# A change to a kernel

A Trainium2 kernel in raw Bass. Each change is traced through the code before it is run; then its result is given, and at the end why.

## The inputs

From the reference program:

~~~python
D_MODEL = 1024
BATCH = 1
SEQ = 512
DEPTH = 2
GRID_W = 64
CTX_LEN = 256
N_MIXERS = 3
DN_ALPHA = (2 * DEPTH) ** 0.25
DN_BETA = (8 * DEPTH) ** -0.25
LN_EPS = 1e-5
RK_HEAD = 64
RK_HEADS = D_MODEL // RK_HEAD
RK_DECAY_LORA = 64
RK_ICLR_LORA = 64
RK_GATE_LORA = 128
RK_DECAY_SCALE = math.exp(-0.5)
RK_GN_EPS = 64e-5
POOL_WINDOWS = (2, 4, 8, 16)
POOL_GROUP = D_MODEL // len(POOL_WINDOWS)
GDN_HEAD = 128
GDN_HEADS = D_MODEL // GDN_HEAD
GDN_CONV = 4
GDN_CHUNK = 64
GDN_NORM_EPS = 1e-6
GDN_IN = 4 * D_MODEL + 4 * GDN_HEADS
D_FF = 2816
N_EXPERTS = 8
TOP_K = 2
D_FF_EXPERT = 1408
N_RWKV_LAYERS = len(range(0, DEPTH, N_MIXERS))
N_POOL_LAYERS = len(range(1, DEPTH, N_MIXERS))
N_GDN_LAYERS = len(range(2, DEPTH, N_MIXERS))
N_DENSE_LAYERS = len(range(0, DEPTH, 2))
N_MOE_LAYERS = len(range(1, DEPTH, 2))
DEPTH_2 = 1
HEAD_DIM = 64
MIX_WIDTH = D_MODEL
WIDTH_A = MIX_WIDTH // 2
WIDTH_B = MIX_WIDTH - WIDTH_A
N_HEADS_A = WIDTH_A // HEAD_DIM
CONV_WIDTH = 3
def setup_inputs(seed=0):
    out = dict(first_inputs(seed))
    for name, value in second_inputs(seed + 1).items():
        if name != "x":
            out[name + "_2"] = value
    return out
def setup_inputs(seed=0):
    import zlib
    import numpy as np
    out = dict(_drawn_inputs(seed))
    spreads = {}
    factors = {'ctx': 5.675,
     'c_ctx': 5.844,
     'rk_w1': 3.408,
     'rk_w2': 3.507,
     'rk_k_k': 6.218,
     'rk_lnx_g': 3.09,
     'rk_lnx_b': 8.0,
     'moe_router_b': 5.662,
     'norm1_g_2': 3.198,
     'q_norm_a_2': 8.0,
     'k_norm_a_2': 8.0,
     'q_norm_b_2': 8.0,
     'k_norm_b_2': 8.0,
     'lambda_q1_2': 3.799,
     'lambda_k1_2': 3.555,
     'lambda_q2_2': 4.277,
     'lambda_k2_2': 3.64,
     'conv_b_2': 5.056}
    for name, (base, spread) in spreads.items():
        noise = np.random.default_rng([zlib.crc32(name.encode()), seed]).standard_normal(out[name].shape)
        drawn = base * np.exp(spread * noise) if base else spread * noise
        out[name] = jnp.asarray(drawn.astype(out[name].dtype))
    for name, factor in factors.items():
        out[name] = (out[name] * factor).astype(out[name].dtype)
    return out
~~~

## The kernel

This version passes the check below. Parts that the changes do not touch are left out, as marked.

~~~python
from contextlib import ExitStack
import numpy as np
from concourse import mybir
from concourse.bass import AP, IndirectOffsetOnAxis, ds
F32 = mybir.dt.float32
I32 = mybir.dt.int32
F32R = mybir.dt.float32r
ALU = mybir.AluOpType
ACT = mybir.ActivationFunctionType
AX = mybir.AxisListType.X
P = 128
D = 1024
KT = D // P
SEQ = 512
CTX = 256
TOK = CTX + SEQ
# ... lines 17 to 20 left out
NE = 8
# ... lines 22 to 32 left out
GRID_W = 64
CH = 64
# ... lines 35 to 58 left out
    def __init__(self, sem, names, first=0):
        self.sem, self.names, self.next, self.first = sem, list(names), 0, first
        assert len(set(self.names)) == len(self.names)
    def at(self, name, it=0):
        return it * len(self.names) + self.names.index(name) + (1 + self.first)
# ... lines 64 to 67 left out
    def did(self, name):
        assert self.names[self.next % len(self.names)] == name, (name, self.names[self.next % len(self.names)])
        self.next += 1
        return self.sem, 1
class Ring:
    def __init__(self, nc, ctx):
# ... lines 74 to 79 left out
        self.split = [ctx.enter_context(nc.semaphore(f"w_split{s}")) for s in range(SLOTS)]
# ... lines 81 to 140 left out
        n, at, width = self.where(item)
        before = item - 2
# ... lines 143 to 151 left out
        n, at, width = self.where(item)
# ... lines 153 to 155 left out
    def up(self, pe, ps, n, hi, lo, entered=None):
# ... lines 157 to 193 left out
class Entry:
    def __init__(self, kernel, ctx, name, src, own, gamma, beta, layer, scale, shift, SQ, R, H, HH, HL):
        self.k, self.nc, self.src, self.own, self.SQ, self.R, self.H, self.HH, self.HL = kernel, kernel.nc, src, own, SQ, R, H, HH, HL
        self.gamma, self.beta, self.center = gamma, beta, beta is not None
        self.by, self.plus = (kernel.mod[:, layer, at:at + KT, 0] for at in (scale, shift))
        self.cols = kernel.sb(ctx, name + "_cols", 2, KT)
# ... lines 200 to 213 left out
        ps, src, SQ, mean = self.k.ps, self.src, self.SQ, self.k.con("mean")
# ... lines 215 to 229 left out
    def scalar(self, act, weights):
        S, dve_m, act_m = self.nc.scalar, self.dve_m, self.act_m
# ... lines 232 to 240 left out
        for k in range(KT):
            act.wait_ge(dve_m.sem, dve_m.at(f"n{k}"))
            S.activation(self.HH[:, k, :], self.own[:, k, :], ACT.Identity, bias=self.cols[:, 1, k:k + 1],
                         scale=self.cols[:, 0, k:k + 1]).then_inc(self.k.s_hi, 1)
            if k % 2:
                S.activation(self.H[:, k, :], self.own[:, k, :], ACT.Identity, bias=self.cols[:, 1, k:k + 1],
                             scale=self.cols[:, 0, k:k + 1]).then_inc(*act_m.did(f"h{k}"))
# ... lines 248 to 251 left out
    def vector(self, dve, weights):
        V, SQ, R, src, own, dve_m, act_m, ps = (self.nc.vector, self.SQ, self.R, self.src, self.own, self.dve_m, self.act_m, self.k.ps)
# ... lines 254 to 267 left out
        V.tensor_tensor(self.cols[:, 0, :], self.gamma, self.by, ALU.mult).then_inc(*dve_m.did("by"))
        if self.center:
            V.tensor_tensor(self.cols[:, 1, :], self.beta, self.by, ALU.mult).then_inc(*dve_m.did("scaled"))
            dve.wait_ge(dve_m.sem, dve_m.at("scaled"))
            V.tensor_tensor(self.cols[:, 1, :], self.cols[:, 1, :], self.plus, ALU.add).then_inc(*dve_m.did("plus"))
        else:
            V.tensor_copy(self.cols[:, 1, :], self.plus).then_inc(*dve_m.did("plus"))
# ... lines 275 to 287 left out
        for k in range(KT + 2):
            if k < KT:
                V.tensor_tensor(own[:, k, :], src[:, k, :], R[:, :], ALU.mult).then_inc(*dve_m.did(f"n{k}"))
# ... lines 291 to 309 left out
def project(pe, ring, ps, n, m_tiles, k_tiles, moving, width=BANK, between=None):
# ... lines 311 to 320 left out
class Kernel:
    def __init__(self, nc, A):
        self.nc, self.A = nc, A
        self.ctx = ExitStack()
        self.held = []
    def sb(self, ctx, name, *shape):
        return ctx.enter_context(self.nc.sbuf_tensor("sb_" + name, [P, *shape], F32))
# ... lines 328 to 337 left out
    def marks(self, name, names, first=0):
        return Marks(self.sem(name), names, first)
    def sem(self, name):
        sem = self.nc.alloc_semaphore(name=name)
# ... lines 342 to 359 left out
            self.cst = self.sb(ctx, "consts", KEPT)
# ... lines 361 to 363 left out
            self.ps = ctx.enter_context(nc.psum_tensor("ps", [P, 8, BANK], F32))
# ... lines 365 to 395 left out
    def opening(self, h, xx, xk, xv, xr, TW, TA, TG, s_wr):
        nc, A, ring, ps, mod = self.nc, self.A, self.ring, self.ps, self.mod
        S, V, G = nc.scalar, nc.vector, nc.gpsimd
        NR, NADA = KT // 2, 8
        R = SEQ // GRID_W
# ... lines 401 to 413 left out
        with ExitStack() as st:
            KV, row = self.sb(st, "kv", 2, 2, TOK), self.sb(st, "ada_row", 4, BANK)
            first = [ring.buf[s][:, 0:2048] for s in range(3)]
# ... lines 417 to 424 left out
            with nc.Block() as block:
                @block.sync
                def _(sp):
                    sp.dma_start(self.par[:, :], A["params"]).then_inc(s_par, 16)
                    for c in range(NADA):
                        sp.dma_start(first[c], A["w_ada"][c]).then_inc(s_in[c], 16)
                    sp.dma_start(self.cst[:, :], A["consts"][:, 0:KEPT]).then_inc(s_cst, 16)
                    sp.dma_start(h[:, :, 0:CTX], A["ctxT"]).then_inc(s_x, 16)
                    sp.dma_start(h[:, :, CTX:TOK], A["xT"]).then_inc(s_x, 16)
# ... lines 434 to 445 left out
                def _(pe):
# ... lines 447 to 474 left out
                    for i, (q, need, src) in enumerate((("w", "xw", xk), ("a", "xa", xv))):
                        for k in range(KT):
                            pe.wait_ge(dve_m.sem, dve_m.at(f"{need}{k}"))
                            lora(i, k, src, ((0, HALF), (HALF, TOK))).then_inc(*pe_m.did(f"{q}{k}"))
# ... lines 479 to 503 left out
                def _(act):
# ... lines 505 to 520 left out
                    for k in range(KT):
                        S.activation(xr[:, k, :], xx[:, k, CTX:TOK], ACT.Copy, scale=self.col("mu", 5 * 8 + k)).then_inc(s_gm, 1)
# ... lines 523 to 542 left out
                def _(pool):
# ... lines 544 to 554 left out
                    for k in range(4, KT):
                        to, back = (CTX + GRID_W, CTX) if k < 6 else (CTX, CTX + GRID_W)
                        n = SEQ - GRID_W
                        G.tensor_tensor(xx[:, k, to:to + n], h[:, k, back:back + n], h[:, k, to:to + n], ALU.subtract).then_inc(s_shp, 1)
# ... lines 559 to 569 left out
                def _(dve):
# ... lines 571 to 573 left out
                    V.tensor_tensor(mod[:, 0, 0:16, :], ps[:, 4, 0:32].rearrange("p (a b) -> p a b", b=2),
                                    self.col("adab", 0, 16).unsqueeze(2).broadcast_to([P, 16, 2]), ALU.add).then_inc(s_mod, 1)
# ... lines 576 to 586 left out
                    for k in range(4):
                        to, back = (slice(1, GRID_W), slice(0, GRID_W - 1)) if k < 2 else (slice(0, GRID_W - 1), slice(1, GRID_W))
# ... lines 589 to 596 left out
                    for name, mu, dst, free in (("xw", 1, xk, None), ("xa", 4, xv, None), ("xk", 2, xk, "w"), ("xv", 3, xv, "a")):
                        for k in range(KT):
# ... lines 599 to 603 left out
                            mix(mu, dst, k, 0).then_inc(*dve_m.did(f"{name}{k}"))
# ... lines 605 to 633 left out
                                                           op1=ALU.add).then_inc(s_acc, 1)
                    dve.wait_ge(s_mod, 4)
                    V.tensor_scalar(mod[:, 0, 32:40, 0], mod[:, 0, 32:40, 0], 1.0, None, ALU.add)
    def pairs(self, TW, TA, TG, YG, xr, s_wr):
# ... lines 638 to 645 stand in the diff
        def lat(n):
            return n >= CCH
        def chunk_at(n, d):
            if d == 0:
# ... lines 650 to 658 left out
        def front(g):
            p, q = divmod(g, QUADS)
            return p, [4 * q + i for i in range(4)]
        def quad(g):
            p, cur = front(g) if g < NG else (None, [])
            pp, prev = front(g - 1) if g else (None, [])
            out = []
            for i in range(4):
                out += [(p, f"score{n}") for n in cur[i:i + 1]]
                out += [(pp, f"akv{n}") for n in prev[i:i + 1]]
                out += [(p, f"trans{n}") for n in cur[i:i + 1]]
            out += [(p, f"first{n}") for n in cur]
# ... lines 671 to 674 left out
            for lev in range(LAST + 1):
                for head in "XT":
                    for n in cur:
                        out.append((p, f"{head}{lev}.{n}"))
                        if turns and (head == "X" or n % 4):
                            out.append(turns.pop(0))
                        if head == "T" and lev < LAST:
# ... lines 682 to 687 stand in the diff
            if x in ("Gkq", "Pw1", "Pa0", "Pa1", "Pnorm", "Pg"):
                for n in range(turn, turn + 1 + (x in ("Pnorm", "Pg"))):
                    plan.append(("receptance", 0, n))
                turn = n + 1
            plan.append(("feature", 0, x))
        for p in range(N):
            rec = [x for q in range(QUADS) for x in quad(QUADS * p + q)]
            cut = main.index("Gin1") + 1
            ready = [("feature", p + 1, x) for x in main] if p + 1 < N else []
# ... lines 697 to 704 left out
            first, turn, stop = 4, len(quad(QUADS * p)), len(rec) - 12
            done = [0, 0]
            for i, x in enumerate(rec):
                for at, (side, lo, hi) in enumerate(((early, first, turn), (after, turn, stop))):
                    due = len(side) * min(max(i - lo, 0), hi - lo) // (hi - lo)
                    plan += side[done[at]:due]
                    done[at] = due
                plan.append(("rec", *x))
        plan += [("rec", *x) for x in quad(NG)] + [("output", N - 1, x) for x in outs]
        fronts = [x for kind, p, x in plan if kind == "rec" and p == 0 and x.rstrip("0123456789.") in FRONT]
# ... lines 715 to 725 stand in the diff
        f_pe, f_act, f_dve, f_pool = (self.marks("feat_" + e, [x[1:] for x in feats if x[0] == c])
                                      for e, c in (("pe", "P"), ("act", "A"), ("dve", "D"), ("pool", "G")))
        o_pe, o_act, o_dve, o_pool = (self.marks("out_" + e, [x[1:] for x in outs if x[0] == c])
                                      for e, c in (("pe", "P"), ("act", "A"), ("dve", "D"), ("pool", "G")))
        s_scan, s_mask, s_omka, s_diag = self.sem("scan_in"), self.sem("masks_in"), self.sem("one_minus_ka"), self.sem("masks_with_diagonal")
        s_kw, s_v, s_r2 = ([self.sem(f"{q}_in{u}") for u in range(2)] for q in ("k_w", "v", "r"))
        s_r, s_re, s_rst = self.sem("r_summed"), self.sem("r_copied"), [self.sem(f"r_stored{i}") for i in range(4)]
        with ExitStack() as st:
            k2, r2, kq = self.sb(st, "k", 2, TOK), self.sb(st, "r", 2, SEQ), self.sb(st, "kq", TOK)
            kk, t1 = self.sb(st, "kk", TOK), self.sb(st, "t1", TOK)
            a, cs = self.sb(st, "a", 2, TOK), self.sb(st, "cs", 2, TOK)
            V2, BON, GT = self.sb(st, "v", 2, TOK), self.sb(st, "bon", 2, SEQ), self.sb(st, "g", 2, SEQ)
            SG, EX, PI = (self.sb(st, n, 2, 2, TOK) for n in ("sg", "ex", "Pi"))
# ... lines 739 to 751 stand in the diff
            def split(x):
                head = x.rstrip("0123456789.")
                rest = x[len(head):].split(".")
                return head, int(rest[-1]), int(rest[0])
            def place(p, n):
                return (QUADS * p + n // 4) % 2, n % 4
            def halves(x):
                return x.rearrange("p (a b) -> p a b", a=2)
            with nc.Block() as block:
                @block.sync
                def _(sp):
                    def block(name, hh, n):
                        return A["consts"][hh, CONST[name][0]:CONST[name][1]].rearrange("p (a n) -> p a n", n=P)[:, 0:n, hh]
                    def loads(p):
                        u, kv = p % 2, A["kv_rows"][p]
                        sp.dma_start(k2[:, u, :], kv[:, 0:TOK]).then_inc(s_kw[u], 16)
                        sp.dma_start(W2[:, u, :], A["w_pair"][p]).then_inc(s_kw[u], 16)
                        sp.dma_start(V2[:, u, :], kv[:, TOK:2 * TOK]).then_inc(s_v[u], 16)
# ... lines 770 to 773 left out
                    sp.dma_start(scan[:, :], A["consts"][:, CONST["scan"][0]:CONST["scan"][1]]).then_inc(s_scan, 16)
                    sp.wait_ge(s_r, 2)
                    sp.dma_start(ring.buf[2][:, 0:2 * KT * P], A["w_r"][3]).then_inc(s_wr[3], 16)
                    for hh in heads:
# ... lines 778 to 785 stand in the diff
                    for p in range(2, N):
                        sp.wait_ge(f_pool.sem, f_pool.at("coefin", p - 2))
                        sp.wait_ge(f_pe.sem, f_pe.at("g", p - 2))
                        sp.wait_ge(f_dve.sem, f_dve.at("bonus", p - 2))
                        sp.wait_ge(pe_f.sem, pe_f.at(f"trans{NCH - 1}", p - 2))
# ... lines 791 to 793 left out
                def _(pool):
                    def feature(x, p):
# ... lines 796 to 799 left out
                        def own(name):
# ... lines 801 to 806 left out
                        if x == "ex0":
                            pool.wait_ge(f_dve.sem, f_dve.at("scan0.2", p))
                            if p >= 2:
                                pool.wait_ge(pe_f.sem, pe_f.at(f"trans{NCH - 1}", p - 2))
# ... lines 811 to 867 left out
                    for kind, p, x in plan:
# ... lines 869 to 876 left out
                                output(x[1:], p).then_inc(*o_pool.did(x[1:]))
                            continue
                        head, n, lev = split(x)
                        s, i = place(p, n)
# ... lines 881 to 887 stand in the diff
                                            ALU.add).then_inc(*pool_f.did(f"I{n}"))
                            pool.wait_ge(pool_f.sem, pool_f.at(f"I{n}", p))
                            G.tensor_tensor(TB[:, s, i, :, 1, :], M, mT[:, :, :],
                                            ALU.mult).then_inc(*pool_f.did(f"firstT{n}"))
                @block.tensor
                def _(pe):
                    def feature(x, p):
# ... lines 895 to 898 left out
                        def both(lhsT, src):
                            for b in range(2):
                                last = pe.matmul(ps[:, 6 + b, 0:H6], lhsT, src[:, b * H6:(b + 1) * H6], start=True, stop=True)
                            return last
                        if x == "w0":
# ... lines 904 to 907 left out
                            return both(W[:, 0:P], TW)
# ... lines 909 to 943 left out
                    for kind, p, x in plan:
# ... lines 945 to 963 left out
                        head, n, lev = split(x)
                        if head in ("first", "turn"):
                            continue
                        s, i = place(p, n)
                        u = p % 2
                        M, tr, tb, at_, x2 = LK[:, s, i], TR[:, s, i], TB[:, s, i], AT[:, i], Xs[:, i]
                        FA, FB, FK, FR, v = EX[:, u], SG[:, u], PI[:, u], FR2[:, u], V2[:, u, :]
# ... lines 971 to 976 stand in the diff
                                pe.wait_ge(s_re, KT)
                            if n == CCH:
                                pe.wait_ge(f_pool.sem, f_pool.at("R", p))
                            if n >= 4:
                                pe.wait_ge(act_f.sem, act_f.at(f"t{LAST}.{n - 4}", p))
                            elif p:
                                pe.wait_ge(act_f.sem, act_f.at(f"t{LAST}.{n + 8}", p - 1))
                            for d in range(2):
                                for o, w in ((0, FB), (2, FK)):
                                    for half in range(1 + lat(n)):
                                        for hh in heads:
                                            to = 256 * d + (o + half) * CH
                                            src = FR[hh, d, chunk_at(n, d) - CTX:chunk_at(n, d) - CTX + CH] if half else FA[hh, d, at(d)]
                                            last = pe.matmul(ps[hh, i, to:to + CH], w[hh, d, at(d)], src, start=True, stop=True)
                        elif head == "trans":
                            if n == 0:
                                pe.wait_ge(s_v[u], 16 * (p // 2 + 1))
                            if n:
                                pe.wait_ge(act_f.sem, act_f.at(f"tr{n - 1}", p))
                            elif p:
                                pe.wait_ge(act_f.sem, act_f.at(f"tr{NCH - 1}", p - 1))
# ... lines 998 to 1001 left out
                            for d in range(2):
                                for o, src in enumerate((FA[:, d, at(d)], FK[:, d, at(d)], v[:, at(d)], FB[:, d, at(d)])):
                                    for hh in heads:
# ... lines 1005 to 1018 stand in the diff
                                pe.wait_ge(dve_f.sem, dve_f.at(f"turn{lev - 1}.{n}", p))
# ... lines 1020 to 1029 stand in the diff
                                pe.wait_ge(act_c.sem, act_c.at(f"akv{n - 1}", p))
                            elif n:
                                pe.wait_ge(dve_c.sem, dve_c.at(f"z{n - 1}", p))
                            elif p:
                                pe.wait_ge(act_c.sem, act_c.at(f"U{NCH - 1}", p - 1))
                            for d in range(2):
                                for hh in heads:
                                    pe.matmul(ps[hh, 5, d * CH:(d + 1) * CH], M[hh, d, 2, :], tr[hh, d, 2, :], start=True, stop=True)
                            for d in range(2):
                                for hh in heads:
                                    last = pe.matmul(ps[hh, 5, P + d * CH:P + (d + 1) * CH], tr[hh, d, 0, :], tb[hh, d, 1, :],
                                                     start=True, stop=True)
                        elif head == "U":
# ... lines 1043 to 1045 left out
                            for d in range(2):
                                to = 2 * P + d * CH
                                for hh in heads:
                                    last = pe.matmul(ps[hh, 5, to:to + CH], tb[hh, d, 1, :], at_[hh, 0, d, :], start=True, stop=(n == 0))
                                if n:
                                    for hh in heads:
                                        last = pe.matmul(ps[hh, 5, to:to + CH], at_[hh, 1, d, :], Zb[hh, n % 2, d, :],
                                                         start=False, stop=True)
                        elif head == "Z":
                            pe.wait_ge(act_c.sem, act_c.at(f"U{n}", p))
                            for d in range(2):
                                to = 3 * P + d * CH
# ... lines 1058 to 1064 left out
                        elif head == "Y":
                            pe.wait_ge(act_c.sem, act_c.at(f"U{n}", p))
                            if n < 8:
                                pe.wait_ge(act_f.sem, act_f.at(f"tr{(n | 3) + 4}", p))
                            elif p + 1 < N:
                                pe.wait_ge(act_f.sem, act_f.at(f"tr{(n | 3) - 8}", p + 1))
                            if n > CCH:
                                pe.wait_ge(act_c.sem, act_c.at(f"Y{n - 1}", p))
                            for d in range(2):
                                to = d * CH
# ... lines 1075 to 1081 left out
                        last.then_inc(*(pe_f if head in FRONT else pe_c).did(x))
                @block.scalar
                def _(act):
                    def feature(x, p):
# ... lines 1086 to 1088 left out
                        if x in ("w0", "w1", "a0", "a1"):
                            pe(x)
                            d = int(x[1])
                            if x == "w0" and p >= 2:
                                act.wait_ge(pe_f.sem, pe_f.at(f"trans{NCH - 1}", p - 2))
                            if x == "a0" and p:
                                act.wait_ge(f_pool.sem, f_pool.at("kds", p - 1))
                            dst = SG[:, u, d, :] if x[0] == "w" else a[:, d, :]
# ... lines 1097 to 1105 left out
                                act.wait_ge(f_pool.sem, f_pool.at("A", p - 1))
# ... lines 1107 to 1144 left out
                    for kind, p, x in plan:
# ... lines 1146 to 1160 left out
                            continue
                        head, n, lev = split(x)
                        s, i = place(p, n)
                        if head == "trans":
# ... lines 1165 to 1173 stand in the diff
                            S.activation(AT[:, i].rearrange("p a d n -> p (a d n)"), ps[:, 5, 0:256],
                                         ACT.Copy).then_inc(*act_c.did(x))
                        elif head == "U":
                            act.wait_ge(pe_c.sem, pe_c.at(x, p))
                            S.activation(Us[:, :, :].rearrange("p d n -> p (d n)"), ps[:, 5, 256:384], ACT.Copy,
                                         scale=-1.0).then_inc(*act_c.did(x))
                        elif head == "Y":
# ... lines 1181 to 1183 left out
                            to, step = chunk_at(n, 0) - CTX, SEQ + chunk_at(n, 1) - chunk_at(n, 0)
                            y = Y[:, 0, to:to + CH]
                            dst = AP(y.tensor, y.offset, [y.ap[0], (step, 2), (1, CH)])
                            S.activation(dst, ps[:, 4, 0:P].rearrange("p (d n) -> p d n", d=2),
                                         ACT.Copy).then_inc(*act_c.did(x))
                @block.vector
                def _(dve):
# ... lines 1191 to 1225 left out
                    for kind, p, x in plan:
# ... lines 1227 to 1235 left out
                            continue
                        head, n, lev = split(x)
                        s, i = place(p, n)
# ... lines 1239 to 1250 stand in the diff
                            V.tensor_tensor(LK[:, s, i, :, ::by, :], ps[:, i, :].rearrange("p (d o n) -> p d o n", d=2, o=4)[:, :, ::by, :],
                                            mC[:, :, ::by, :], ALU.mult).then_inc(*dve_f.did(f"LK{n}"))
                        elif head == "first":
# ... lines 1254 to 1265 stand in the diff
                            step = NCH + (chunk_at(n, 1) - chunk_at(n, 0)) // CH
                            V.tensor_tensor(Zb[:, (n + 1) % 2, :, :], ps[:, 5, 3 * P:4 * P].rearrange("p (d n) -> p d n", d=2),
                                            AP(end.tensor, end.offset, [end.ap[0], (step, 2), (0, CH)]),
                                            ALU.mult).then_inc(*dve_c.did(f"z{n}"))
    def residual(self, name, src, n, m_tiles, k_tiles, moving, layer, gate, alpha, load_x=None, parts=False):
        with ExitStack() as st:
            split = None
            if parts:
                split = Split(self.nc, st, self.ring, name, m_tiles * k_tiles * P)
                split.whole = [moving(k) for k in range(k_tiles)]
                split.x_hi, split.x_lo = (st.enter_context(self.nc.sbuf_tensor(f"sb_{name}_{q}", [P, k_tiles, SEQ], F32R))
# ... lines 1277 to 1283 left out
    def residual_block(self, name, src, n, m_tiles, k_tiles, moving, layer, gate, alpha, load_x, split):
        nc, ring, ps, X = self.nc, self.ring, self.ps, self.X
        T = X if alpha is None else self.T
        V = nc.vector
# ... lines 1288 to 1290 left out
        with nc.Block() as block:
            @block.sync
            def _(sp):
                if load_x is not None:
                    sp.dma_start(X[:, :, :], load_x).then_inc(s_x, 16)
# ... lines 1296 to 1304 left out
            def _(act):
# ... lines 1306 to 1311 left out
                if alpha is not None:
                    nc.scalar.activation(T[:, :, :], X[:, :, :], ACT.Copy, scale=alpha).then_inc(s_a, 1)
# ... lines 1314 to 1339 left out
    def norm(self, name, src, gamma, beta, layer, scale, shift, center=True):
        nc, ps, X, H, mod = self.nc, self.ps, self.X, self.H, self.mod
        V, S = nc.vector, nc.scalar
        tiles = range(KT)
# ... lines 1344 to 1350 left out
        with ExitStack() as st:
            SQ, R = self.sb(st, name + "sq", KT, SEQ), self.sb(st, name + "r", SEQ)
            gs = self.sb(st, name + "gs", KT)
            with nc.Block() as block:
# ... lines 1355 to 1390 left out
                def _(dve):
# ... lines 1392 to 1411 left out
                    for k in tiles:
                        dst = src if center else H
                        V.tensor_tensor(dst[:, k, :], src[:, k, :], R[:, :], ALU.mult).then_inc(*dve_m.did(f"n{k}"))
# ... lines 1415 to 1424 left out
    def ffn(self):
        nc, A, ring, ps, H, X, mod = self.nc, self.A, self.ring, self.ps, self.H, self.X, self.mod
        S, V = nc.scalar, nc.vector
# ... lines 1428 to 1434 left out
        with ExitStack() as st:
# ... lines 1436 to 1482 left out
            with nc.Block() as block:
# ... lines 1484 to 1518 left out
                def _(act):
                    enter.scalar(act, lambda: flow.leading(act, 0))
                    for s, trip, c in steps(FT):
# ... lines 1522 to 1524 left out
                        if c == 12:
                            act.wait_ge(enter.act_m.sem, enter.act_m.at(f"x{KT - 1}"))
                            S.activation(X[:, :, :], X[:, :, :], ACT.Copy, scale=ALPHA).then_inc(s_scaled, 1)
# ... lines 1528 to 1574 left out
        self.T = self.right(self.t, "t_again")
        self.norm("ln01", X, self.col("lng", 8, 8), self.col("lnb", 8, 8), 1, 8, 0)
    def pool(self):
        nc, ring, ps, X, T, H = self.nc, self.ring, self.ps, self.X, self.T, self.H
        V = nc.vector
        R, WIDE = SEQ // GRID_W, GRID_W + 2 * PADW
# ... lines 1581 to 1583 left out
        with ExitStack() as st:
            pads = [self.sb(st, f"pad{i}", KT, R, WIDE) for i in range(2)]
            gps = self.sb(st, "gps", KT)
            with nc.Block() as block:
# ... lines 1588 to 1591 left out
                def _(act):
                    nc.scalar.activation(T[:, :, :], X[:, :, :], ACT.Copy, scale=ALPHA).then_inc(s_a, 1)
# ... lines 1594 to 1657 left out
    def spread(self):
        nc, A, ps, H = self.nc, self.A, self.ps, self.H
        V, S = nc.vector, nc.scalar
# ... lines 1661 to 1669 left out
        with ExitStack() as st:
            L = self.sb(st, "logit", TT, NE)
            cmp, eq = self.sb(st, "cmp", TT, NE, NE), self.sb(st, "eqs", TT, NE, NE)
            rank, E, Z, mx, first, second, sel, row, tmp = (
# ... lines 1674 to 1676 left out
            rw, rb, low = self.sb(st, "rw", KT * NE), self.sb(st, "rb", NE), self.sb(st, "low", NE * NE)
            before, steps = self.sb(st, "before", P), self.sb(st, "steps", 4 + ITEMS)
# ... lines 1679 to 1681 left out
            with nc.Block() as block:
                @block.sync
                def _(sp):
                    sp.dma_start(rw[:, :], A["w_router"]).then_inc(s_w, 16)
                    sp.dma_start(rb[:, :], A["router_b"].broadcast_to([P, NE])).then_inc(s_w, 16)
                    sp.dma_start(low[:, :], A["tie_mask"].broadcast_to([P, NE * NE])).then_inc(s_w, 16)
                    sp.dma_start(before[:, :], A["before"]).then_inc(s_w, 16)
                    sp.dma_start(steps[:, :], A["steps"].broadcast_to([P, 4 + ITEMS])).then_inc(s_w, 16)
# ... lines 1690 to 1726 left out
                def _(dve):
# ... lines 1728 to 1731 left out
                    V.tensor_tensor(L[:, :, :], ps[:, 6, 0:TT * NE].rearrange("p (t e) -> p t e", e=NE),
                                    rb[:, :].unsqueeze(1).broadcast_to([P, TT, NE]), ALU.add).then_inc(*dve_m.did("lg"))
                    mine("lg")
                    other = L[:, :, :].unsqueeze(2).broadcast_to(full)
                    own = L[:, :, :].unsqueeze(3).broadcast_to(full)
                    V.tensor_tensor(cmp[:, :, :, :], other, own, ALU.is_gt).then_inc(*dve_m.did("gt"))
                    V.tensor_tensor(eq[:, :, :, :], other, own, ALU.is_equal).then_inc(*dve_m.did("eq"))
# ... lines 1739 to 1746 left out
                    V.tensor_scalar(first[:, :, :], rank[:, :, :], 0.5, None, ALU.is_lt).then_inc(*dve_m.did("first"))
                    V.tensor_scalar(sel[:, :, :], rank[:, :, :], 1.5, None, ALU.is_lt).then_inc(*dve_m.did("sel"))
                    mine("sel")
                    V.tensor_tensor(second[:, :, :], sel[:, :, :], first[:, :, :], ALU.subtract).then_inc(
# ... lines 1751 to 1762 left out
                    V.tensor_tensor(E[:, :, :], E[:, :, :], mx[:, :, 1:2].broadcast_to([P, TT, NE]), ALU.mult).then_inc(
                        *dve_m.did("gate"))
                    mine("gate")
                    V.tensor_tensor(tmp[:, :, :], E[:, :, :], first[:, :, :], ALU.mult).then_inc(*dve_m.did("ga0"))
# ... lines 1767 to 1775 left out
                    V.tensor_tensor(c4[:, :, :], cnt[:, :].unsqueeze(2).broadcast_to([P, NE, 4]),
                                    steps[:, 0:4].unsqueeze(1).broadcast_to([P, NE, 4]), ALU.is_gt).then_inc(
# ... lines 1778 to 1824 left out
        nc, A, ring, ps = self.nc, self.A, self.ring, self.ps
        V, S = nc.vector, nc.scalar
# ... lines 1827 to 2045 left out
    def collect(self):
        nc, A, ps, T, X = self.nc, self.A, self.ps, self.T, self.X
        V, S = nc.vector, nc.scalar
# ... lines 2049 to 2086 left out
    def attention(self):
        nc, A, ring, ps, X, T, H, mod = self.nc, self.A, self.ring, self.ps, self.X, self.T, self.H, self.mod
        V, S = nc.vector, nc.scalar
        with ExitStack() as st:
            NORM = self.before("qkv_squares", KT + 1, SEQ)
            QK = self.sb(st, "qk", 16, SEQ)
            VV = self.sb(st, "vv", 2, TT, BANK)
            lam = self.sb(st, "lamv", 8)
            self.qkv(QK, VV, lam, NORM)
            O = self.B0
# ... lines 2097 to 2105 left out
    def qkv(self, QK, VV, lam, NORM):
        nc, A, ring, ps, H = self.nc, self.A, self.ring, self.ps, self.H
        V, S = nc.vector, nc.scalar
# ... lines 2109 to 2119 left out
        self.T, self.B0 = self.right(self.t, "t_more"), self.right(self.b, "b0_more")
        with ExitStack() as st:
            SQ, R = H, self.sb(st, "qk_r", SEQ)
# ... lines 2123 to 2274 left out
    def heads(self, QK, VV, lam, O):
        nc, ps = self.nc, self.ps
        V, S, G = nc.vector, nc.scalar, nc.gpsimd
        GW = SEQ + (TT - 1) * P
        units = [(t, kind, q) for t in range(TT) for kind in (1, 0) for q in range(TT)]
        U, HUGE = len(units), 3.0e38
# ... lines 2281 to 2305 left out
        with ExitStack() as st:
# ... lines 2307 to 2313 left out
            PR, ON, R = self.sb(st, "pr", 6, SEQ), self.sb(st, "on", 2, SEQ), self.sb(st, "on_r", SEQ)
            low, sums, inv = (self.sb(st, n, U, 2) for n in ("score_low", "exp_sums", "exp_inverse"))
            heads = (slice(0, 64), slice(64, P))
# ... lines 2317 to 2483 left out
    def convffn(self):
        nc, A, ring, ps, X, H, mod = self.nc, self.A, self.ring, self.ps, self.X, self.H, self.mod
        V, S = nc.vector, nc.scalar
# ... lines 2487 to 2606 left out
def _constants():
# ... lines 2608 to 2612 left out
    same = (i[:, None] // CH) == (i[None, :] // CH)
# ... lines 2614 to 2624 left out
    for m in LEVELS:
        low = same & (a // (2 * m) == b // (2 * m)) & (a % (2 * m) >= m) & (b % (2 * m) < m)
# ... lines 2627 to 2634 left out
def _layout(z):
# ... lines 2636 to 2691 left out
    head = 2 * np.arange(16)[:, None] + np.arange(P)[None] // CH
# ... lines 2693 to 2726 left out
    A = {n: nc.dram_tensor(n, a.shape, mybir.dt.from_np(a.dtype), kind="ExternalInput").ap()
         for n, a in arrays.items()}
# ... lines 2729 to 2734 left out
~~~

## The check

Each version is built for the chip and then run in the instruction-level simulator with its race detector on. The run must end, and the outputs must be finite and agree with the reference within bounds. A version can fail by a data race, a semaphore race, a deadlock, NaN or inf, wrong values, a read of memory that it has not written, or a refusal by the build. The simulator fills memory that was never written with NaN and refuses most reads of bytes that still belong to an earlier tile.

## Change 1, to the kernel above

~~~diff
--- before.py
+++ after.py
@@ -638,8 +638,8 @@
         nc, A, ring, ps = self.nc, self.A, self.ring, self.ps
         V, S, G = nc.vector, nc.scalar, nc.gpsimd
         N, QUADS = KT, NCH // 4
-        NG, LAST, H6, MASKS = N * QUADS, 4, TOK // 2, 12
-        FRONT = ("score", "trans", "first", "X", "T", "turn")
+        NG, LAST, H6, MASKS, SUB = N * QUADS, 4, TOK // 2, 22, 32
+        FRONT = ("score", "trans", "first", "X", "T", "S", "turn")
         SC_CUTS = ((0, 256), (256, 512), (512, 768))
         REC_CUTS = tuple((a, a + P) for a in range(0, TOK, P))
         OUT_CUTS = tuple((a, a + P) for a in range(0, SEQ, P))
@@ -682,6 +682,7 @@
                             turns.append((p, f"turn{lev}.{n}"))
                     if links:
                         out += links.pop(0)
+            out += [(p, f"S{LAST}.{n}") for n in cur]
             return out
         plan, turn = [], 0
         for x in main:
@@ -715,11 +716,14 @@
         links = [x for kind, p, x in plan if kind == "rec" and p == 0 and x not in fronts]
         def following(names, table):
             return [y + x[len(x.rstrip("0123456789.")):] for x in names for y in table.get(x.rstrip("0123456789."), ())]
-        pe_f = self.marks("front_pe", [x for x in fronts if x.rstrip("0123456789.") in ("score", "trans", "X", "T")])
+        pe_f = self.marks("front_pe", [x for x in fronts if x.rstrip("0123456789.") in ("score", "trans", "X", "T", "S")])
         pe_c = self.marks("chain_pe", links)
-        act_f = self.marks("front_act", following(fronts, {"trans": ["tr"], "T": ["t"]}))
+        act_f = self.marks("front_act", following([x for x in fronts if not x.startswith((f"T{LAST - 1}.", f"T{LAST}."))],
+                                                    {"trans": ["tr"], "T": ["t"], "S": ["t"]}))
         act_c = self.marks("chain_act", following(links, {"akv": ["akv"], "U": ["U"], "Y": ["Y"]}))
-        dve_f = self.marks("front_dve", following(fronts, {"score": ["LK"], "first": ["first"], "X": ["x"], "turn": ["turn"]}))
+        dve_f = self.marks("front_dve", [x for x in following(fronts, {"score": ["LK"], "first": ["first"], "X": ["x"], "turn": ["turn"],
+                                                               "T": ["wide"]})
+                                         if not x.startswith("wide") or x.startswith(f"wide{LAST - 1}.")])
         dve_c = self.marks("chain_dve", [f"z{x[1:]}" for x in links if x[0] == "Z"])
         pool_f = self.marks("front_pool", following(fronts, {"score": ["I", "firstT"]}))
         feats = main + late
@@ -739,13 +743,17 @@
             FR2, PE2, OMKA = self.sb(st, "FR", 2, 2, SEQ), self.sb(st, "pend", 2, 2, NCH), self.sb(st, "omka", N)
             Y, YS, W2 = self.sb(st, "Y", 2, SEQ), self.sb(st, "ysum", 2, SEQ), self.sb(st, "w_pair", 2, 5 * P)
             Zb, Us = self.sb(st, "Z", 2, 2, CH), self.sb(st, "Us", 2, CH)
-            mC, mL, mT = self.sb(st, "mask_score", 2, 4, CH), self.sb(st, "mask_level", 6, 2, CH), self.sb(st, "mask_turned", 2, CH)
+            mC, mL, mT = self.sb(st, "mask_score", 2, 4, CH), self.sb(st, "mask_level", LAST, 2, SUB), self.sb(st, "mask_turned", 2, CH)
+            id1, own_half = self.sb(st, "id_sub", SUB), self.sb(st, "own_half", 2)
             RB = self.sb(st, "r_rows", 4, SEQ)
             id2, scan = self.sb(st, "id_twice", CH), self.sb(st, "scan_steps", TOK)
-            TB, AT, Xs = self.sb(st, "tb", 2, 4, 2, 2, CH), self.sb(st, "at", 4, 2, 2, CH), self.sb(st, "xs", 4, 2, CH)
+            TB, AT, Xs = self.sb(st, "tb", 2, 4, 2, 2, CH), self.sb(st, "at", 4, 2, 2, CH), self.sb(st, "xs", 4, 2, SUB)
             LK = ring.all[:, 0:8 * 512].rearrange("p (s i d o n) -> p s i d o n", s=2, i=4, d=2, o=4)
             TR = ring.all[:, 8 * 512:16 * 512].rearrange("p (s i d o n) -> p s i d o n", s=2, i=4, d=2, o=4)
             heads = (slice(0, CH), slice(CH, P))
+            subs = [slice(g * SUB, (g + 1) * SUB) for g in range(4)]
+            low, high = slice(0, SUB), slice(SUB, CH)
+            homes = (low, high, low, high)
             pair0 = COLS["pair"][0]
             def par(i, p):
                 return self.par[:, pair0 + 9 * p + i:pair0 + 9 * p + i + 1]
@@ -778,8 +786,13 @@
                         for o in (0, 2):
                             for d in range(2):
                                 sp.dma_start(mC[hh, d, o:o + 2, :], block("mK", hh, 4)[:, 2 * d:2 * d + 2, :]).then_inc(s_mask, 16)
-                        sp.dma_start(mL[hh, :, :, :].rearrange("p l d n -> p (l d) n"), block("mL", hh, 12)).then_inc(s_mask, 16)
+                        for d in range(2):
+                            sp.dma_start(mT[hh, d, :], block("mL", hh, 2)[:, 1 - d, :]).then_inc(s_mask, 16)
                         sp.dma_start(id2[hh, :], A["consts"][hh, hh]).then_inc(s_mask, 16)
+                    for g in subs:
+                        sp.dma_start(mL[g, :, :, :].rearrange("p l d n -> p (l d) n"),
+                                     block("mL", g, 2 * LAST + 2)[:, 2:2 * LAST + 2, :]).then_inc(s_mask, 16)
+                        sp.dma_start(id1[g, :], A["consts"][g, g]).then_inc(s_mask, 16)
                     r_load(0)
                     loads(1)
                     r_load(1)
@@ -881,7 +894,7 @@
                         u = p % 2
                         if head == "score":
                             if p == 0 and n == 0:
-                                pool.wait_ge(s_diag, 2)
+                                pool.wait_ge(s_diag, 1)
                             pool.wait_ge(dve_f.sem, dve_f.at(f"LK{n}", p))
                             M = LK[:, s, i, :, 0, :]
                             G.tensor_tensor(M, M, id2[:, :].unsqueeze(1).broadcast_to([P, 2, CH]),
@@ -971,6 +984,10 @@
                         ident = self.con("id")
                         def at(d):
                             return slice(chunk_at(n, d), chunk_at(n, d) + CH)
+                        def across(d, g):
+                            own, to = subs[g], 256 + d * SUB
+                            pe.matmul(ps[subs[g ^ 1], i, to:to + SUB], x2[own, 0, :], tb[own, d, 1, homes[g]], start=True, stop=True)
+                            return pe.matmul(ps[own, i, to:to + SUB], tb[own, d, 0, homes[g]], ident[own, own], start=True, stop=True)
                         if head == "score":
                             if n == 0:
                                 pe.wait_ge(f_pool.sem, f_pool.at("K", p))
@@ -1005,14 +1022,21 @@
                                         to = 256 * d + o * CH
                                         last = pe.matmul(ps[hh, 4, to:to + CH], src[hh], ident[hh, hh], start=True, stop=True)
                         elif head == "X":
-                            if lev:
+                            if lev == LAST:
+                                pe.wait_ge(dve_f.sem, dve_f.at(f"wide{lev - 1}.{n}", p))
+                            elif lev:
                                 pe.wait_ge(act_f.sem, act_f.at(f"t{lev - 1}.{n}", p))
                             else:
                                 pe.wait_ge(dve_f.sem, dve_f.at(f"first{n}", p))
                             for d in range(2):
-                                for hh in heads:
-                                    last = pe.matmul(ps[hh, i, d * CH:(d + 1) * CH], M[hh, d, 0, :], tb[hh, d, 0, :],
-                                                     start=True, stop=True)
+                                for g in range(4):
+                                    cols = low if 0 < lev < LAST else homes[g]
+                                    if lev < LAST:
+                                        last = pe.matmul(ps[subs[g], i, d * SUB:(d + 1) * SUB], M[subs[g], d, 0, homes[g]],
+                                                         tb[subs[g], d, 0, cols], start=True, stop=True)
+                                    elif g % 2 == d:
+                                        last = pe.matmul(ps[subs[g ^ 1], i, 0:SUB], M[subs[g], d, 0, homes[g ^ 1]],
+                                                         tb[subs[g], d, 0, cols], start=True, stop=True)
                         elif head == "T":
                             pe.wait_ge(dve_f.sem, dve_f.at(f"x{lev}.{n}", p))
                             if lev:
@@ -1020,10 +1044,17 @@
                             else:
                                 pe.wait_ge(pool_f.sem, pool_f.at(f"firstT{n}", p))
                             for d in range(2):
-                                to = 256 + d * CH
-                                for hh in heads:
-                                    w, src = (tb[hh, d, 1, :], x2[hh, d, :]) if lev < LAST else (x2[hh, d, :], tb[hh, d, 1, :])
-                                    last = pe.matmul(ps[hh, i, to:to + CH], w, src, start=True, stop=True)
+                                to = 256 + d * SUB
+                                for g in range(4):
+                                    own, cols = subs[g], low if 0 < lev < LAST else homes[g]
+                                    if lev < LAST:
+                                        last = pe.matmul(ps[own, i, to:to + SUB], tb[own, d, 1, cols], x2[own, d, :], start=True, stop=True)
+                                    elif d == 0 and g % 2:
+                                        last = across(d, g)
+                        elif head == "S":
+                            pe.wait_ge(pe_f.sem, pe_f.at("T" + x[1:], p))
+                            for g in (0, 2):
+                                last = across(1, g)
                         elif head == "akv":
                             pe.wait_ge(act_f.sem, act_f.at(f"t{LAST}.{n}", p))
                             if n % 4:
@@ -1165,9 +1196,13 @@
                             act.wait_ge(pe_f.sem, pe_f.at(x, p))
                             S.activation(TR[:, s, i].rearrange("p d o n -> p (d o n)"), ps[:, 4, :],
                                          ACT.Copy).then_inc(*act_f.did(f"tr{n}"))
-                        elif head == "T":
+                        elif (head == "T" and lev < LAST - 1) or head == "S":
                             act.wait_ge(pe_f.sem, pe_f.at(x, p))
-                            S.activation(TB[:, s, i, :, int(lev == LAST), :], ps[:, i, 256:384].rearrange("p (d n) -> p d n", d=2),
+                            dst = TB[:, s, i, :, 0, low]
+                            if lev == LAST:
+                                across = TB[:, s, i, 0, 1, high]
+                                dst = AP(across.tensor, across.offset, [across.ap[0], (CH + SUB, 2), (1, SUB)])
+                            S.activation(dst, ps[:, i, 256:256 + CH].rearrange("p (d n) -> p d n", d=2),
                                          ACT.Copy).then_inc(*act_f.did("t" + x[1:]))
                         elif head == "akv":
                             act.wait_ge(pe_c.sem, pe_c.at(x, p))
@@ -1239,12 +1274,14 @@
                         u = p % 2
                         if head == "score" and p == 0 and n == 0:
                             dve.wait_ge(s_mask, MASKS * 16)
+                            V.tensor_tensor(mT[:, :, :], mT[:, :, :], id2[:, :].unsqueeze(1).broadcast_to([P, 2, CH]),
+                                            ALU.add).then_inc(s_diag, 1)
                             V.tensor_tensor(mL[:, :, :, :].rearrange("p l d n -> p (l d) n"), mL[:, :, :, :].rearrange("p l d n -> p (l d) n"),
-                                            id2[:, :].unsqueeze(1).broadcast_to([P, 12, CH]), ALU.add).then_inc(s_diag, 1)
-                            dve.wait_ge(s_diag, 1)
-                            for d in range(2):
-                                last = V.tensor_copy(mT[:, d, :], mL[:, 0, 1 - d, :])
-                            last.then_inc(s_diag, 1)
+                                            id1[:, :].unsqueeze(1).broadcast_to([P, 2 * LAST, SUB]), ALU.add).then_inc(s_diag, 1)
+                            for g in range(4):
+                                V.memset(own_half[subs[g], g % 2:g % 2 + 1], 1.0).then_inc(s_diag, 1)
+                                V.memset(own_half[subs[g], 1 - g % 2:2 - g % 2], 0.0).then_inc(s_diag, 1)
+                            dve.wait_ge(s_diag, 10)
                         if head == "score":
                             dve.wait_ge(pe_f.sem, pe_f.at(x, p))
                             by = 1 if lat(n) else 2
@@ -1254,12 +1291,27 @@
                             dve.wait_ge(pool_f.sem, pool_f.at(f"firstT{n}", p))
                             V.transpose(TB[:, s, i, :, 0, :], TB[:, s, i, :, 1, :]).then_inc(*dve_f.did(x))
                         elif head == "turn":
-                            dve.wait_ge(act_f.sem, act_f.at(f"t{lev}.{n}", p))
-                            V.transpose(TB[:, s, i, :, 1, :], TB[:, s, i, :, 0, :]).then_inc(*dve_f.did(x))
+                            cols = low
+                            if lev == LAST - 1:
+                                dve.wait_ge(dve_f.sem, dve_f.at(f"wide{lev}.{n}", p))
+                                cols = slice(0, CH)
+                            else:
+                                dve.wait_ge(act_f.sem, act_f.at(f"t{lev}.{n}", p))
+                            V.transpose(TB[:, s, i, :, 1, cols], TB[:, s, i, :, 0, cols]).then_inc(*dve_f.did(x))
                         elif head == "X":
                             dve.wait_ge(pe_f.sem, pe_f.at(x, p))
-                            V.tensor_tensor(Xs[:, i], ps[:, i, 0:P].rearrange("p (d n) -> p d n", d=2), mL[:, lev + 1, :, :],
-                                            ALU.mult).then_inc(*dve_f.did("x" + x[1:]))
+                            if lev == LAST:
+                                V.tensor_scalar(Xs[:, i, 0, :], ps[:, i, 0:SUB], -1.0, None, ALU.mult).then_inc(*dve_f.did("x" + x[1:]))
+                            else:
+                                V.tensor_tensor(Xs[:, i], ps[:, i, 0:CH].rearrange("p (d n) -> p d n", d=2), mL[:, lev, :, :],
+                                                ALU.mult).then_inc(*dve_f.did("x" + x[1:]))
+                        elif head == "T" and lev == LAST - 1:
+                            dve.wait_ge(pe_f.sem, pe_f.at(x, p))
+                            both, to = ps[:, i, 256:256 + CH], own_half[:, 0:2]
+                            V.tensor_tensor(TB[:, s, i, :, 0, :].rearrange("p d (h n) -> p d h n", h=2),
+                                            AP(both.tensor, both.offset, [both.ap[0], (SUB, 2), (0, 2), (1, SUB)]),
+                                            AP(to.tensor, to.offset, [to.ap[0], (0, 2), (1, 2), (0, SUB)]),
+                                            ALU.mult).then_inc(*dve_f.did(f"wide{lev}.{n}"))
                         elif head == "Z":
                             dve.wait_ge(pe_c.sem, pe_c.at(x, p))
                             end = PE2[:, u, 0, chunk_at(n, 0) // CH:chunk_at(n, 0) // CH + 1]
~~~

### Trace

1. Hunks, in order.
- Constants: `MASKS` 12→22, `SUB` = 32, head "S" joins `FRONT`.
- `quad`: four `S4.n` items at the end.
- Marks: `pe_f` gains S; `act_f` drops T3, T4 and maps S to `t`; `dve_f` gains `wide3.n`.
- Buffers: `mL` [P,4,2,32], `Xs` [P,4,2,32], new `id1`, `own_half`; slices `subs`, `low`, `high`, `homes`.
- SP: `mT` by DMA, `mL` and `id1` per 32 partitions, all on `s_mask`.
- Pool: `s_diag` wait 2→1.
- PE: `across`; X and T as 32×32 matmuls into bank i; new S.
- ACT: narrower evacuation, strided `dst` at level 4.
- DVE: mask setup, `turn` columns, level-4 negation, `wide`.

2. `s_mask` count. Per head: 2×2 `mC`, 2 `mT`, 1 `id2` = 7, so 14. Per sub: 2, so 8. Total 22, equal to `MASKS`; `dve.wait_ge(s_mask, MASKS * 16)` = 352 is the full count. Old count: (4+1+1)×2 = 12, matching the old constant.

3. `s_diag`. DVE increments: `mT` add 1, `mL` add 1, eight memsets; total 10, and DVE waits for 10. Pool waits for 1. Can another increment meet it? All come from DVE, and the Trainium skill, "PSUM — Partial Sum Buffer", gives the VectorE queue as strict FIFO with engine-attached updates firing on completion. It does not state completion order for VectorE, so step 3 needs a second path: pool's next line is `pool.wait_ge(dve_f.sem, dve_f.at(f"LK{n}", p))`, and LK0 is issued after `dve.wait_ge(s_diag, 10)`. The `mT` data is therefore ordered before pool's read. Whether the wait for 1 among ten increments of one engine counts as a semaphore race stays a small open risk.

4. Mask contents. Old `mT[:, d]` = `mL[:, 0, 1 - d]` after the identity add; new is block `1 - d` plus `id2`: equal. Old `mL[:, lev + 1]` is blocks 2·lev+2, 2·lev+3; new `mL[:, lev]` starts at block 2: equal for lev 0..3, restricted to the diagonal 32×32 block by `[:, 0:n, hh]` with hh = g. Level lev merges blocks of m = 2^(lev+1), so lev 3 has 2m = 32 and stays inside a sub. `own_half` columns 0 and 1 are both set on all four subs, at partitions 0/32/64/96.

5. Mark order. PE's `did(x)` follows `plan`, which includes S. ACT handles T for lev 0..2 and S, naming `"t" + x[1:]` = `t4.n` for S, matching the filtered list. DVE emits `wide3.n` at T3 only. `turn3.n` waits for `wide3.n`, and `turns.append` follows T3.n, so the DVE order is acyclic. At T4, `last` is set for d = 0, g = 1, 3; at X4 for (d0: g 0, 2) and (d1: g 1, 3).

6. Deadlock from moving `t4.n` to the end of the quad? `akv{n}` of the previous quad and `score` of the next wait for `t4`; both lie later in `plan` than S. Links inside the quad (U, Z, Y of `prev`) wait on `akv`, `tr`, `U`, `z`, `Y`, none on the current `t4`. No cycle forms.

7. Levels 0..3, reads. Level 0: X reads `tb[subs[g], d, 0, homes[g]]`, written by `first` over all 64 columns. It writes `ps[subs[g], i, d*32:(d+1)*32]`, covering columns 0:64 on 128 partitions; DVE reads `ps[:, i, 0:CH]`. T writes columns 256:320; ACT copies to slot 0 `low`; `turn` writes slot 1 `low`; levels 1..3 use `cols = low`. At level 3, `wide` reads 256:320 with pattern (32,2),(0,2),(1,32) and multiplies by `own_half`, filling slot 0 block-diagonally; `turn3` transposes all 64 columns by 32×32 blocks. Every read has a writer.

8. Level 4, values. With out = lhsTᵀ·rhs, X = Mᵀ·T0 and T0new = T0·(mask∘X), slot 1 = T0ᵀ. The old last level gave slot 1 = x2ᵀ·tb1. For d = 0, g = 0: M[0:32, high]ᵀ·T11 = (Mᵀ)21·T11, landing on partitions 32:64, columns 0:32. For d = 1, g = 1: (Mᵀ)12·T22 on partitions 0:32. With g = 2, 3 all 128 partitions are written. Negated, `x2[own, 0, :]` holds d = 0 on odd subs, d = 1 on even subs. `across(0, 1)`: x2ᵀ·T22ᵀ to partitions 0:32 is block (1,2) of T0ᵀ; T22ᵀ goes to partitions 32:64; both belong in `high`. `across(1, 0)` fills columns 288:320 for `low`. ACT's `dst` starts at offset 64+32 = 96 and steps 96 to 192 = d 1, slot 1, column 0. The remaining halves keep `turn3`'s values (T11ᵀ and zero for d = 0, T22ᵀ and zero for d = 1). The algebra closes. The sign −1 and the triangle orientation depend on `_constants` lines that are left out.

9. Bank i at level 4, TensorE against TensorE. The Trainium skill, "PSUM — Partial Sum Buffer", states that two TensorE writes from different row tiles of one tiling mode into one bank × quadrant collide, and that software must synchronise them. Quadrants written in bank i:
- X4.n: rows g write quadrant g^1: (0→1), (2→3), (1→0), (3→2). One writer each.
- T4.n: g = 1 writes quadrant 0, then 1; g = 3 writes 2, then 3. Each quadrant has one row tile.
- S4.n: g = 0 writes 1, then 0; g = 2 writes 3, then 2.
X4 against T4: row 0 then row 1 on quadrant 1; ordered by `x4.n`, which DVE raises after waiting for X4.n. T4 against S4: ordered by `pe.wait_ge(pe_f.sem, pe_f.at("T" + x[1:], p))`; MATMULs end in program order, so the increment on `last` covers all four. T3 against X4: `wide3.n`. Different n of one quad use different banks.

10. Bank i, other engines. X0 follows `first`←`firstT`←LK. X lev waits `t{lev-1}` (ACT read done). T lev waits `x{lev}`. `wide` waits T3; X4 waits `wide`. ACT reads after S4.n, with DVE's `x4.n` done before T4. The next `score` waits `t4.{n-4}` or `t4.{n+8}`. Each pair is ordered.

11. `TB` and `Xs`. ACT's level-4 write to slot 1: T4 reads `tb[1or3, 0, 1, high]`, S reads `tb[0or2, 1, 1, low]`; both finish before S's increment. `turn3` precedes T4 by the wait for `turn{lev-1}`. ACT's `t0` write to slot 0 follows X0 and `first`; `t` lev follows T lev, which waited for `turn{lev-1}`. `wide` writes slot 0 after T3, hence after `turn2`. `Xs` at X lev+1 is rewritten after `t` or `wide`, hence after T read it; the next quad's X0 follows `score`, which waits `t4`. Pool's `firstT` rewrite of set s follows LK←`score` two quads on; the waits that protect it from U's read of slot 1 are unchanged, partly in lines left out.

12. Legality. Matmul operands start at 0/32/64/96 with both inputs on the same partitions; the Trainium skill, "TensorE: Matmul & The Clock Gate", allows these tile positions, and also notes a quadrant-3 bug for one bus, without saying that it refuses such tiles. All matmuls use `start=True`. `wide` takes one PSUM tensor input, four dimensions. SBUF use shrinks overall.

13. Weighing. No fault certain on every schedule was found. Possible ones, in order of meeting: a build refusal of 32×32 tiles at partition 96; the `s_diag` wait for 1; a bank conflict tracked more coarsely than the quadrant, as X at every level has four row tiles writing bank i unsynchronised; the level-4 sign. The riskiest new access is S4's write from rows 0 and 2 into quadrants that T4 wrote from rows 1 and 3, closed by PE's wait on T4's own mark. The forecast is a pass.

Verdict before the run: it passes the check (chance of passing: 66 in 100).

### Result

The version passed the check. It also gave the right result on a Trainium2 chip.

## Why change 1 passed

A near version failed with a data race:

~~~text
PsumBankConflict: PSUM bank conflict (core 0): PE WRITE(ps) and the earlier PE WRITE(ps) both use PSUM bank 0, partitions 32-63, and nothing orders them: the earlier instruction is PE instruction #832 and engine PE is only synchronized with PE instructions through #818. PSUM collision: two Tensor Engine matmuls from different row tiles (stationary operands at SBUF partitions 32 and 0, tiling mode 32x32) write the same PSUM bank quadrant (partitions 32-63 and 32-63) without ordering. The PE array runs different row tiles of one tiling mode concurrently; on trn2 this is NRT error 1004 (PSUM_COLLISION) at 4 or more fp32 columns per matmul and silently wrong sums at 1-2 columns.
[cut]
~~~

From that version to this one:

~~~diff
--- before.py
+++ after.py
@@ -640,5 +640,5 @@
         N, QUADS = KT, NCH // 4
         NG, LAST, H6, MASKS, SUB = N * QUADS, 4, TOK // 2, 22, 32
-        FRONT = ("score", "trans", "first", "X", "T", "turn")
+        FRONT = ("score", "trans", "first", "X", "T", "S", "turn")
         SC_CUTS = ((0, 256), (256, 512), (512, 768))
         REC_CUTS = tuple((a, a + P) for a in range(0, TOK, P))
@@ -683,4 +683,5 @@
                     if links:
                         out += links.pop(0)
+            out += [(p, f"S{LAST}.{n}") for n in cur]
             return out
         plan, turn = [], 0
@@ -716,7 +717,8 @@
         def following(names, table):
             return [y + x[len(x.rstrip("0123456789.")):] for x in names for y in table.get(x.rstrip("0123456789."), ())]
-        pe_f = self.marks("front_pe", [x for x in fronts if x.rstrip("0123456789.") in ("score", "trans", "X", "T")])
+        pe_f = self.marks("front_pe", [x for x in fronts if x.rstrip("0123456789.") in ("score", "trans", "X", "T", "S")])
         pe_c = self.marks("chain_pe", links)
-        act_f = self.marks("front_act", [x for x in following(fronts, {"trans": ["tr"], "T": ["t"]}) if not x.startswith(f"t{LAST - 1}.")])
+        act_f = self.marks("front_act", following([x for x in fronts if not x.startswith((f"T{LAST - 1}.", f"T{LAST}."))],
+                                                    {"trans": ["tr"], "T": ["t"], "S": ["t"]}))
         act_c = self.marks("chain_act", following(links, {"akv": ["akv"], "U": ["U"], "Y": ["Y"]}))
         dve_f = self.marks("front_dve", [x for x in following(fronts, {"score": ["LK"], "first": ["first"], "X": ["x"], "turn": ["turn"],
@@ -983,4 +985,8 @@
                         def at(d):
                             return slice(chunk_at(n, d), chunk_at(n, d) + CH)
+                        def across(d, g):
+                            own, to = subs[g], 256 + d * SUB
+                            pe.matmul(ps[subs[g ^ 1], i, to:to + SUB], x2[own, 0, :], tb[own, d, 1, homes[g]], start=True, stop=True)
+                            return pe.matmul(ps[own, i, to:to + SUB], tb[own, d, 0, homes[g]], ident[own, own], start=True, stop=True)
                         if head == "score":
                             if n == 0:
@@ -1044,7 +1050,10 @@
                                     if lev < LAST:
                                         last = pe.matmul(ps[own, i, to:to + SUB], tb[own, d, 1, cols], x2[own, d, :], start=True, stop=True)
-                                    elif g % 2 != d:
-                                        pe.matmul(ps[subs[g ^ 1], i, to:to + SUB], x2[own, 0, :], tb[own, d, 1, cols], start=True, stop=True)
-                                        last = pe.matmul(ps[own, i, to:to + SUB], tb[own, d, 0, cols], ident[own, own], start=True, stop=True)
+                                    elif d == 0 and g % 2:
+                                        last = across(d, g)
+                        elif head == "S":
+                            pe.wait_ge(pe_f.sem, pe_f.at("T" + x[1:], p))
+                            for g in (0, 2):
+                                last = across(1, g)
                         elif head == "akv":
                             pe.wait_ge(act_f.sem, act_f.at(f"t{LAST}.{n}", p))
@@ -1188,5 +1197,5 @@
                             S.activation(TR[:, s, i].rearrange("p d o n -> p (d o n)"), ps[:, 4, :],
                                          ACT.Copy).then_inc(*act_f.did(f"tr{n}"))
-                        elif head == "T" and lev != LAST - 1:
+                        elif (head == "T" and lev < LAST - 1) or head == "S":
                             act.wait_ge(pe_f.sem, pe_f.at(x, p))
                             dst = TB[:, s, i, :, 0, low]
~~~

The riskiest place is the last level's writes into bank i. `across(d, g)` issues two 32×32 matmuls from row tile `subs[g]`, one into `subs[g ^ 1]` and one into `subs[g]`. For d = 0, g = 1 the tile at partition 32 writes partitions 0-31 and 32-63, columns 256:288. For d = 1, g = 0 the tile at partition 0 writes the same two quadrants, columns 288:320.

The rule is in the message and in the Trainium skill, "PSUM — Partial Sum Buffer": different row tiles of one tiling mode may not write one bank × quadrant unordered. PE queue order does not keep them apart.

The near version's `elif g % 2 != d` issued both directions in one T step with no wait between them. Its message names bank 0, partitions 32-63, stationary operands at 32 and 0. The pair is likely the d = 0, g = 1 identity matmul (#832) and the d = 1, g = 0 `x2` matmul.

This version keeps only `d == 0 and g % 2` in T and moves d = 1 to head "S", behind `pe.wait_ge(pe_f.sem, pe_f.at("T" + x[1:], p))`, incremented by T4's last matmul. ACT now evacuates after "S", and `act_f` maps "S" to `t`, so `t4.n` follows all eight matmuls.

The trace in hindsight. Step 9 decided it: it listed the row tile writing each quadrant and closed T4 against S4 with PE's wait on its own mark, the line the near version lacked.

Step 12's "All matmuls use `start=True`" is too wide: it holds for the changed matmuls, while the unchanged U has one with `start=False`.

Step 8 (sign, triangle orientation) and steps 6 and 11 (U's waits) rested on left-out lines; step 4 assumed the level-mask layout from a partly printed `_constants`.

The result settles step 13's doubts: the build accepted tiles at partition 96, `pool.wait_ge(s_diag, 1)` raised no semaphore race, and four row tiles in distinct quadrants of one bank raised no conflict. The −1 gave right values, in the chip run too.

To carry over. When a change cuts matmuls into 32×32 tiles whose outputs land in another quadrant (`g ^ 1`), list for each PSUM bank and quadrant which row tile writes it. Two different row tiles of one tiling mode that write the same bank and quadrant need a semaphore wait or an explicit drain between them, even on disjoint columns and on the same PE queue.
